# A change to a kernel

A Trainium2 kernel in Tile. Each change is traced through the code before it is run; then its result is given, and at the end why.

## The inputs

From the reference program:

~~~python
D_MODEL = 1024
BATCH = 1
SEQ = 512
DEPTH = 1
N_MIXERS = 2
NORM_EPS = 1e-6
ADA_STD = 0.5
MLA_HEADS = 8
Q_LORA = 256
KV_LORA = 256
QK_NOPE = 128
QK_ROPE = 64
V_HEAD = 128
ROPE_THETA = 10000.0
Q_BLOCK = 128
MLA_SCALE = (QK_NOPE + QK_ROPE) ** -0.5
MLA_IN_DIM = Q_LORA + KV_LORA + QK_ROPE
SSM_INNER = 2 * D_MODEL
SSM_HEAD_DIM = 64
SSM_HEADS = SSM_INNER // SSM_HEAD_DIM
SSM_GROUPS = 8
SSM_HPG = SSM_HEADS // SSM_GROUPS
SSM_STATE = 128
SSM_CONV = 4
SSM_CONV_DIM = SSM_INNER + 2 * SSM_GROUPS * SSM_STATE
SSM_IN_DIM = SSM_INNER + SSM_CONV_DIM + SSM_HEADS
SSM_CHUNK = 128
N_EXPERTS = 32
TOP_K = 4
EXPERT_FF = D_MODEL
SWIGLU_LIMIT = 7.0
SWIGLU_ALPHA = 1.702
MOE_BLOCK = 256
kernel_name = "hybrid_mla_ssd_moe_adaln"
~~~

The reference program's inputs, by name, type and shape:

~~~text
x: float32 [1, 512, 1024]
c: float32 [1, 1024]
positions: int32 [1, 512]
w_mod: float32 [1, 1024, 6144]
b_mod: float32 [1, 6144]
g_mix_norm: float32 [1, 1024]
g_ffn_norm: float32 [1, 1024]
mla_w_in: float32 [1, 1024, 576]
mla_g_q: float32 [1, 256]
mla_g_kv: float32 [1, 256]
mla_w_q_up: float32 [1, 256, 1536]
mla_w_kv_up: float32 [1, 256, 2048]
mla_w_out: float32 [1, 1024, 1024]
ssm_w_in: float32 [0, 1024, 6176]
ssm_conv_w: float32 [0, 4, 4096]
ssm_conv_b: float32 [0, 4096]
ssm_dt_bias: float32 [0, 32]
ssm_a_log: float32 [0, 32]
ssm_d: float32 [0, 32]
ssm_g_norm: float32 [0, 2048]
ssm_w_out: float32 [0, 2048, 1024]
moe_w_router: float32 [1, 1024, 32]
moe_b_router: float32 [1, 32]
moe_w_gate_up: float32 [1, 32, 1024, 2048]
moe_b_gate_up: float32 [1, 32, 2048]
moe_w_down: float32 [1, 32, 1024, 1024]
moe_b_down: float32 [1, 32, 1024]
g_final: float32 [1024]
~~~

## The kernel

This version passes the check below. Parts that the changes do not touch are left out, as marked.

~~~python
import math
from contextlib import ExitStack
import numpy as np
import concourse.bass as bass
import concourse.tile as tile
from concourse import mybir
from concourse._compat import with_exitstack
FT = mybir.dt.float32
FR = mybir.dt.float32r
BF = mybir.dt.bfloat16
I32 = mybir.dt.int32
U32 = mybir.dt.uint32
AF = mybir.ActivationFunctionType
OP = mybir.AluOpType
PSUM = bass.MemoryType.PSUM
DRAM = bass.MemoryType.DRAM
S, D, H = 512, 1024, 8
NT, KD = S // 128, D // 128
E, K, F = 32, 4, 1024
# ... lines 20 to 33 stand in the diff
    c = np.zeros((128, NCONST), np.float32)
    p = np.arange(128)
    c[:, C_ID:C_ID + 128] = np.eye(128)
    c[:, C_MASK:C_MASK + 128] = np.where(p[:, None] >= p[None, :], 0.0, -1e30)
    c[:, C_TRI:C_TRI + 128] = p[:, None] < p[None, :]
    c[:, C_DUP:C_DUP + 128] = p[:, None] % 64 == p[None, :] % 64
    for b in range(4):
        sel = p[:, None] == 32 * b + p[None, :] % 32
        c[:, C_SELC + 128 * b:C_SELC + 128 * (b + 1)] = sel
        c[:, C_SELS + 128 * b:C_SELS + 128 * (b + 1)] = np.where(p[None, :] % 64 < 32, -1.0, 1.0) * sel
    inv = np.float32(1.0) / (10000.0 ** (np.arange(0, 64, 2) / 64)).astype(np.float32)
# ... lines 45 to 54 left out
def trunk(ctx, tc, a, out, dbg=None):
    nc = tc.nc
    V, A, PE, G, SY = nc.vector, nc.scalar, nc.tensor, nc.gpsimd, nc.sync
    dbg = dbg or {}
    pool = lambda st, name, bufs=1, **kw: st.enter_context(tc.tile_pool(name=name, bufs=bufs, **kw))
    const = pool(ctx, "const")
    ring = pool(ctx, "ring", RING1)
    wide = pool(ctx, "wide", NH, reuse_waits="tile")
    dram = pool(ctx, "dram", space=DRAM)
    ctx.enter_context(tc.manual_schedule())
    def high(src, hi, lo):
        A.activation(hi, src, AF.Copy)
    def low(src, hi, lo):
        V.tensor_tensor(lo, src, hi.bitcast(FT), OP.subtract)
# ... lines 69 to 71 left out
    def mm3(ps, w, x, start, stop):
        PE.matmul(ps, w[0], x[0], start=start, stop=False)
        PE.matmul(ps, w[0], x[1], start=False, stop=False)
        PE.matmul(ps, w[1], x[0], start=False, stop=stop)
    def rsqrt_steps(st, name, v):
        n = v.shape[1]
        y = st.tile([128, n], FT, name=name + "y")
        t = st.tile([128, n], FT, name=name + "t")
        yield V.tensor_scalar(y.bitcast(I32), v.bitcast(I32), -0.5, float(0x5f3759df), op0=OP.mult, op1=OP.add)
# ... lines 81 to 89 left out
        yield V.tensor_scalar(t, y, y, v, op0=OP.mult, op1=OP.mult)
        yield V.tensor_scalar(t, t, -1.0 / 8192, 3.0 / 32, op0=OP.mult, op1=OP.add)
        yield V.tensor_tensor(v, t, y, OP.mult)
    def rsqrt(st, name, v):
        for _ in rsqrt_steps(st, name, v):
            pass
    cst = const.tile([128, 512], FT, name="cst")
    ident = cst[:, C_ID:C_ID + 128]
    ones = const.tile([128, 1], FT, name="ones")
# ... lines 99 to 106 stand in the diff
    ab = ExitStack()
    abp = pool(ab, "abp", side="right")
    qk = pool(ab, "qk", 2, side="right")
    p1 = pool(ph1, "p1")
    w1 = pool(ph1, "w1", 2)
    q1 = pool(ph1, "q1", 3, space=PSUM)
    q1l = pool(ph1, "q1l", space=PSUM)
    AX = mybir.AxisListType.X
    ct = p1.tile([128, KD], FT, name="ct")
# ... lines 116 to 118 left out
    pos = p1.tile([128, 128], I32, name="pos")
# ... lines 120 to 123 left out
    SY.dma_start(cst, a["consts"][:, :512])
    sel = p1.tile([128, NCONST - 512], FT, name="sel")
# ... lines 126 to 132 left out
    NQ = KD // 2
# ... lines 134 to 149 left out
    A.activation(cond, ct, AF.Silu)
# ... lines 151 to 159 left out
    ts = lambda o, i, c0, c1, **kw: step(V.tensor_scalar, o, i, c0, c1, **kw)
    sub = lambda o, n, c: step(V.scalar_tensor_tensor, o, n, -c, r, op0=OP.mult, op1=OP.add)
    step(V.tensor_copy, r, pos)
    ts(r, r, small[:, 28:29], None, op0=OP.mult)
    ts(n1, r, 1.0 / big, MAGIC, op0=OP.mult, op1=OP.add)
    ts(n1, n1, MAGIC, None, op0=OP.subtract)
# ... lines 166 to 168 left out
    ts(n2, n2, 0.5 / math.pi, MAGIC, op0=OP.mult, op1=OP.add)
    ts(n2, n2, MAGIC, None, op0=OP.subtract)
    for n, c in ((n2, ds[0]), (n1, cs[3]), (n1, cs[4]), (n2, ds[1]), (n1, cs[5]), (n2, ds[2])):
        sub(r, n, c)
    ts(r, r, lim, -lim, op0=OP.min, op1=OP.max)
    ts(n1, r, -1.0, None, op0=OP.mult)
    step(V.tensor_tensor, n1, n1, r, OP.max)
    ts(n1, n1, -1.0, math.pi / 2, op0=OP.mult, op1=OP.add)
    step(A.activation, n2, r, AF.Sin)
    step(A.activation, n1, n1, AF.Sin)
# ... lines 179 to 183 left out
    xnT = p1.tile([128, KD, S], FT, name="xnT")
    junk = xnT[:, 0:2].rearrange("p a b -> p (a b)")
    for t in range(NT):
        A.activation(junk, xt[:, t], AF.Square, accum_out=ss[:, t:t + 1])
    some_rot(12)
    for i in range(2):
        v = ss[:, 2 * i:2 * i + 2]
        V.tensor_scalar(v, v, 1.0 / D, EPS, op0=OP.mult, op1=OP.add)
        for _ in rsqrt_steps(p1, f"rx{i}", v):
            some_rot(min(1, len(rot) - 2))
    m0 = p1.tile([128, 2, KD], FT, name="m0")
# ... lines 195 to 198 left out
    def modulate_first(c):
        acc[c] = w1.tile([128, 512], FT, name="acc"), w1.tile([128, 512], FT, name="acc2")
        for k in range(POOL_ROWS):
            A.activation(row(c, k) if k else acc[c][1], row(c, k), AF.Copy, scale=cond[:, k:k + 1])
            if k:
                G.tensor_tensor(acc[c][1], acc[c][1], row(c, k), OP.add)
    def modulate(c, k0=POOL_ROWS, k1=KD):
# ... lines 206 to 212 left out
    def shift_scale(c):
        pm = q1.tile([128, S], FT, name="pt")[:, :4]
        for i in range(4):
            q = slice(i * 128, (i + 1) * 128)
            PE.matmul(pm[:, i:i + 1], acc[c][0][:, q], ones, start=True, stop=True)
        k = slice(2 * c, 2 * c + 2)
        V.tensor_tensor(m0[:, :, k], pm.rearrange("p (s k) -> p s k", s=2), bT[:, :, k], OP.add)
        V.scalar_tensor_tensor(m0[:, 1, k], m0[:, 1, k], 1.0, gmix[:, k], op0=OP.add, op1=OP.mult)
    def scale_x(t):
        A.activation(xt[:, t], xt[:, t], AF.Copy, scale=ss[:, t:t + 1])
    def turn_xn(t, g):
        pt = q1.tile([128, S], FT, name="pt")
        for k in range(4):
            PE.transpose(pt[:, k * 128:(k + 1) * 128], xt[:, t, (4 * g + k) * 128:(4 * g + k + 1) * 128], ident)
        return xnT[:, 4 * g:4 * g + 4, t * 128:(t + 1) * 128], pt.rearrange("p (k s) -> p k s", k=4)
    def turned(t, o, i):
        if t < 2:
            V.tensor_copy(o, i)
        else:
            A.activation(o, i, AF.Copy)
# ... lines 233 to 246 left out
    def mod_parts(groups, accs, bufs, load=mod_load):
        for g in groups:
            even, odd = macc[g] = [accs.tile([128, D], FT, name=n, bufs=bufs) for n in ("even", "odd")]
            for k in range(0, KD, 2):
                w = load(g, k)
                x, y = w[:, :D], w[:, D:]
                A.activation(x if k else even, x, AF.Copy, scale=cond[:, k:k + 1])
# ... lines 254 to 263 left out
    more = [mod_parts((0, 1, 2, 3), abp, 2)]
    def fill(n=1):
        for _ in range(n):
# ... lines 267 to 280 left out
    def rotary_tables():
        for src, c, dst in ((n1, C_SELC, CC), (n2, C_SELS, SS)):
            pt = q1.tile([128, S], FT, name="pt")
# ... lines 284 to 291 left out
    def w_low(k, E=V):
# ... lines 293 to 357 left out
    A.activation(p1.tile([128, 1], FT, name="warm"), ones, AF.Exp)
# ... lines 359 to 364 left out
    half = slice(0, 64), slice(64, 128)
# ... lines 366 to 374 left out
        ps = q1.tile([128, S], FT, name="pt")[:, :4]
# ... lines 376 to 394 left out
    new = lambda: q1.tile([128, S], FT, name="pt")
# ... lines 396 to 405 left out
    sums = square_sums(1)
    for _ in norms(1, *sums):
# ... lines 408 to 429 left out
    ps = new()
# ... lines 431 to 440 left out
    ps = pl[next(free)]
# ... lines 442 to 448 left out
    for _ in zip(range(6), steps):
        pass
    turned_low(turned_q, 1)
    for _ in steps:
# ... lines 453 to 457 left out
    gt = stay.tile([128, D], FT, name="gt")
    bt = stay.tile([128, NBIAS], FR, name="bt")
# ... lines 460 to 506 left out
        ps = qP.tile([128, S], FT, name="prod")
# ... lines 508 to 517 left out
    def split_wo(k, new, E=V):
# ... lines 519 to 556 left out
    def turn(h):
# ... lines 558 to 573 left out
        ps = qS.tile([128, S], FT, name="s") if h == H - 1 else qO.tile([128, S], FT, name="o")
# ... lines 575 to 585 left out
    def bias_gt():
# ... lines 587 to 589 left out
        G.tensor_tensor(gt[0:1], gt[0:1], b, OP.add)
        yield
    def mod_row(i):
        for n in range(2):
            c = slice(n * 512, (n + 1) * 512)
            ps = qP.tile([128, 512], FT, name="prod")
            PE.matmul(ps, ones.to_broadcast([128, 128]), macc[i][0][:, c], start=True, stop=True)
# ... lines 597 to 610 left out
    for h in range(H):
# ... lines 612 to 614 left out
        turn(h)
# ... lines 616 to 635 left out
        if h == H - 2:
            for g in range(4):
                load_wo(g)
            split_wo(0, new_wide, G)
# ... lines 640 to 654 left out
        if h == H - 2:
            add_bias = bias_gt()
            next(add_bias)
            split_wo(1, new_wide, G)
# ... lines 659 to 674 left out
    again = dict(reuse_waits="tile")
    r4s = ExitStack()
    ringr = pool(ctx, "ringr", side="right", **again)
    r4 = pool(r4s, "r4", side="right", **again)
    p3s = ExitStack()
    p3 = pool(p3s, "p3", **again)
    w3 = pool(p3s, "w3", 2, **again)
    u3 = pool(p3s, "u3", 2, **again)
    q3y = pool(p3s, "q3y", 2, space=PSUM, **again)
    q3t = pool(p3s, "q3t", 2, space=PSUM, **again)
    q3s = ExitStack()
    q3l = pool(q3s, "q3l", 1, space=PSUM, side="right", **again)
    tl = lambda name, *s, dt=FT: r4.tile([128, *s], dt, name=name)
    bc = lambda x, *s: x.to_broadcast([128, *s])
    AX = mybir.AxisListType.X
    NP = NT * K
    g2 = w3.tile([128, D], FT, name="g2", bufs=1)
    G.dma_start(g2, a["rows"][:, 4096:5120].to_broadcast([128, D]))
    iota = tl("iota", 128)
    G.iota(iota, pattern=[[1, 128]], base=0, channel_multiplier=0, allow_small_or_imprecise_dtypes=True)
    atiro = tl("atiro", E)
    G.iota(atiro, pattern=[[-1, E]], base=E - 1, channel_multiplier=0, allow_small_or_imprecise_dtypes=True)
    tokid = tl("tokid", NT, K)
    G.iota(tokid, pattern=[[128, NT], [0, K]], base=-512, channel_multiplier=1, allow_small_or_imprecise_dtypes=True)
    pid = tl("pid", 1)
    G.iota(pid, pattern=[[0, 1]], base=512, channel_multiplier=1, allow_small_or_imprecise_dtypes=True)
# ... lines 701 to 704 left out
    for k in range(4, KD):
        split_wo(k, lambda: p3.tile([128, 2048], FR, name="wo", bufs=4))
    load_x(0)
    load_x(1)
    raw_bias = ring_load(a["biases"], NBIAS)
    nring = [0]
    rings = [ring] * RING1 + [ringr] + [oring] * NT
    def chunk(dt=FT):
        i = nring[0] % NRING
        nring[0] += 1
        return rings[i].tile([128, 2048], dt, name="ring")
    def load(kind, j, src, raw, on=SY):
        c = 4 * kind + j if kind < 2 else 4 + 2 * kind + j
        on.dma_start(raw, src(c))
        return raw
    def source(b):
        if b < E:
            if b < ST:
                return lambda c: a["w_ex"][E - 1 - b, c]
            if b not in who:
                who[b] = expert(se[0:1, b:b + 1])
# ... lines 726 to 728 left out
    who, raws = {}, {}
    slots = []
    for b in range(NEXP):
        slots += [(b, 0, j) for j in range(4)]
        if b:
            slots += [(b - 1, 3, j) for j in range(2)]
        slots += [(b, 1, j) for j in range(4)] + [(b, 2, j) for j in range(2)]
    slots += [(NEXP - 1, 3, j) for j in range(2)]
    ahead = slots[:AHEAD] + slots[AHEAD + 1:]
    for s in ahead[:RING1 + 1]:
        raws[s] = load(*s[1:], source(s[0]), chunk())
    two = lambda n, dt: (const.tile([128, w], dt, name=n + str(w)) for w in (ST, NB))
    selx, selx2 = two("selx", FR)
    for p in range(0, 128, 32):
        V.tensor_copy(selx[p:p + 32, :ST], cst[0:32, :ST])
    tri = tl("tri", 128, dt=BF)
    V.tensor_copy(tri, cst[:, C_TRI:C_TRI + 128])
    oneb = tl("oneb", 128, dt=BF)
    V.memset(oneb, 1.0)
    ys, us = {}, {}
    def parts_at(t):
        return ((0, 512), (512, 1024)) if t + 1 < NT else ((0, 512), (512, 768), (768, 1024))
    def out_proj(t, hooks):
        y = ys[t] = [q3y.tile([128, 512], FT, name=f"y{n % 2}")[:, :c1 - c0] for n, (c0, c1) in enumerate(parts_at(t))]
        steps = [(n, k) for k in range(KD) for n in range(2)] if t == 0 else [(n, k) for n in range(len(y)) for k in range(KD)]
        for i, (n, k) in enumerate(steps):
            for f in hooks.get(i, ()):
                f()
            for s, part in ((0, 0), (0, 1), (1, 0)):
                PE.matmul(y[n], oT[t][:, s, k], wo[k][part][:, slice(*parts_at(t)[n])], start=k == s == part == 0,
                          stop=k == KD - 1 and s == 1)
    kept = [[0, []] for _ in range(3)]
# ... lines 761 to 763 left out
            return k[1][-1]
        k[0] += 1
        return k[1][(k[0] - 1) % n]
    ws, split_already, spl = {}, set(), []
    new_part = new_wide, lambda: spl[0].tile([128, 2048], FR, name="wL", bufs=NL)
    def prepare(slots, src, halves=(0, 1)):
        for s in slots:
            keep = s[0] >= E
# ... lines 772 to 779 stand in the diff
                (high, low)[i](raws[s], *ws[s])
    lgs = tl("lgs", NT, E)
    m8 = tl("m8", NT, 8)
    i8 = tl("i8", NT, 8, dt=U32)
    ex = tl("ex", NT, K)
    oh = tl("oh", NT, K, E)
    picked = tl("picked", NT, E, dt=BF)
    gate = tl("gate", NT, K)
    gs = tl("gs", NT, 2)
    sl = tl("sl", NT, K)
    val = tl("val", NT, K)
# ... lines 791 to 795 left out
    def turn_u(u, c0, c1):
        n = (c1 - c0) // 128
        pt = q3t.tile([128, 4, 128], FT, name="pt")
        for k in range(n):
            PE.transpose(pt[:, k], u[:, c0 + k * 128:c0 + (k + 1) * 128], ident)
        hTs[c0] = w3.tile([128, 4, 128], FT, name="hT")
        A.activation(hTs[c0][:, :n], pt[:, :n], AF.Copy)
    def router(ps, c0, c1):
        for k in range(c0 // 128, c1 // 128):
            PE.matmul(ps, hTs[c0][:, k - c0 // 128], wr[:, k], start=k == 0, stop=k == KD - 1)
    def residual(t, n):
        if n == 0:
            us[t] = xr[t], w3.tile([128, D], FT, name="x1")
        u, x1 = us[t]
        c = slice(*parts_at(t)[n])
        V.tensor_tensor(x1[:, c], ys[t][n], modr[0][:, c], OP.mult)
        V.tensor_tensor(x1[:, c], x1[:, c], u[:, c], OP.add)
        V.tensor_tensor(u[:, c], x1[:, c], modr[2][:, c], OP.mult)
        A.activation(ys[t][n], x1[:, c], AF.Square, scale=1.0 / 32, accum_out=s2[:, t, n:n + 1])
        if c.stop == D and t + 1 < NT:
            G.dma_start(accd[t * 128:(t + 1) * 128], x1)
# ... lines 817 to 824 left out
    def finish(t):
        u, r = us[t][0], s2[:, t, 3:4]
        A.activation(g2, u, AF.Copy, scale=r)
        G.tensor_tensor(g2, g2, modr[1], OP.add)
        G.dma_start(h2d[t * 128:(t + 1) * 128], g2)
        if t + 2 < NT:
            load_x(t + 2)
    def finish_last(t, n):
        c = slice(n * 512, (n + 1) * 512)
        u, r = us[t][0][:, c], s2[:, t, 3:4]
        if n == 0:
            A.activation(u, u, AF.Copy, scale=r)
            G.tensor_tensor(u, u, modr[1][:, c], OP.add)
        else:
            V.scalar_tensor_tensor(u, u, r, modr[1][:, c], op0=OP.mult, op1=OP.add)
    def row_gt(ps, n):
        PE.matmul(ps, ones.to_broadcast([128, 128]), gt[:, n * 512:(n + 1) * 512], start=True, stop=True)
        return lambda: A.activation(gt[:, n * 512:(n + 1) * 512], ps, AF.Copy)
    def pos(t):
        return pm[:, 256 + 32 * t:288 + 32 * t]
    def choose(t):
# ... lines 846 to 848 left out
        V.tensor_copy(ex[:, t], i8[:, t, :K])
        V.tensor_tensor(oh[:, t], bc(ex[:, t, :, None], K, E), bc(atiro[:, None, :], K, E), OP.is_equal)
        with nc.allow_low_precision("zeros and ones"):
            V.tensor_reduce(picked[:, t], oh[:, t].rearrange("p k e -> p e k"), axis=AX, op=OP.add)
    def weigh(t):
        V.tensor_scalar(gs[:, t, 0:1], m8[:, t, 0:1], -1.0, None, op0=OP.mult)
        A.activation(gate[:, t], m8[:, t, :K], AF.Exp, bias=gs[:, t, 0:1], accum_out=gs[:, t, 1:2])
    def earlier(t):
        for u in range(t):
            PE.matmul(pos(t), oneb, picked[:, u], start=u == 0, stop=False)
        PE.matmul(pos(t), tri, picked[:, t], start=t == 0, stop=True)
    ohp = {}
    def place(t):
        ohc = r4.tile([128, 2, K, E], FT, name="ohc", bufs=2)
        mine = r4.tile([128, K, E], FT, name="mine", bufs=2)
        ohs = r4.tile([128, K, 128], FT, name="ohs", bufs=2)
        V.tensor_tensor(mine, oh[:, t], bc(pos(t)[:, None, :], K, E), OP.mult)
        V.tensor_reduce(sl[:, t], mine, axis=AX, op=OP.add)
        V.tensor_tensor(val[:, t], tokid[:, t], sl[:, t], OP.subtract)
        V.tensor_tensor(ohs if t + 1 < NT else ohs.bitcast(FR), bc(sl[:, t, :, None], K, 128), bc(iota[:, None, :], K, 128), OP.is_equal)
        ohv = ohc[:, 0] if t + 1 < NT else r4.tile([128, K, E], FR, name="ohv")
        V.tensor_tensor(ohv, oh[:, t], bc(val[:, t, :, None], K, E), OP.mult)
        ohp[t] = ohs, ohc, ohv
    def share(t):
        V.reciprocal(gs[:, t, 1:2], gs[:, t, 1:2])
        G.tensor_scalar(gate[:, t], gate[:, t], gs[:, t, 1:2], None, op0=OP.mult)
        G.tensor_tensor(ohp[t][1][:, 1], oh[:, t], bc(gate[:, t, :, None], K, E), OP.mult)
    def tabulate(t):
        ohs, ohc, _ = ohp[t]
        for k in range(K):
            PE.matmul(tab, ohs[:, k], ohc[:, :, k], start=t == 0 and k == 0, stop=t == NT - 2 and k == K - 1)
    def tabulate_last(kind, ps):
        ohs, ohc, ohv = ohp[NT - 1]
        for k in range(K):
            PE.matmul(ps, ohs[:, k] if kind else ohs[:, k].bitcast(FR), ohc[:, 1, k] if kind else ohv[:, k], start=k == 0, stop=k == K - 1)
    V.scalar_tensor_tensor(modr[2], modr[2], 1.0, g2, op0=OP.add, op1=OP.mult)
    pc = pm[:, 128:128 + E]
    out_proj(0, {6: [lambda c=c: turn_u(modr[1], *c) for c in parts_at(0)], 10: [lambda c=c: router(pc, *c) for c in parts_at(0)]})
    V.tensor_tensor(cb, pc, brow, OP.add)
    A.activation(bt, raw_bias[:, :NBIAS], AF.Copy)
    residual(0, 0)
    for p in (32, 96):
        G.tensor_tensor(bt[p:p + 32], raw_bias[p:p + 32, :NBIAS], bt[p:p + 32].bitcast(FT), OP.subtract)
    for t in range(1, NT):
        s = ahead[RING1 + t]
        raws[s] = load(*s[1:], source(s[0]), chunk())
# ... lines 895 to 906 left out
        place(t - 1)
# ... lines 908 to 910 left out
    for c in ((0, 768), (768, 1024)):
        if c[0]:
            residual(t, 2)
        G.dma_start(accd[t * 128:(t + 1) * 128, slice(*c)], us[t][1][:, slice(*c)])
# ... lines 915 to 923 left out
    earlier(t)
    take_gt = row_gt(q3t.tile([128, 4, 128], FT, name="pt").rearrange("p k s -> p (k s)"), 0)
    finish_last(t, 1)
    for n in range(2):
        A.dma_start(h2d[t * 128:(t + 1) * 128, n * 512:(n + 1) * 512], us[t][0][:, n * 512:(n + 1) * 512])
    take_gt()
    p3s.close()
    op_.close()
# ... lines 932 to 947 stand in the diff
    prepare(slots[1:2], source, (0,))
    prepare(slots[2:AHEAD], source, (0,))
    place(t)
    last = q5.tile([128, 2, 512], FT, name="dn")[:, :, :E]
    tabulate_last(0, last[:, 0])
# ... lines 953 to 958 stand in the diff
    V.tensor_tensor(tabs, tabs, last, OP.add)
    V.tensor_copy(gates, tabs[:, 1, :ST])
    prepare(slots[AHEAD:AHEAD + 1], source, (0,))
    split_already.add((slots[AHEAD], 0))
    q3s.close()
    NX = NB - E
    xe = const.tile([128, NX + 1], I32, name="xe")
    se = const.tile([128, E], I32, name="se")
    late = [[]]
    def rest_of_routing(new_psum):
        r6 = pool(r4s, "r6", side="right", **again)
        f32 = lambda n, *s: r6.tile([128, *s], FT, name=n)
        at_once = [2]
        def do(f):
            if len(late[-1]) >= at_once[0]:
                late.append([])
            late[-1].append(f)
        def wait():
            late.extend([[], []])
        op = lambda f, *x, **kw: do(lambda: f(*x, **kw))
        tt = lambda o, x, y, o_: op(V.tensor_tensor, o, x, y, o_)
        ts = lambda o, x, c0, c1, **kw: op(V.tensor_scalar, o, x, c0, c1, **kw)
# ... lines 981 to 989 stand in the diff
            for t in range(NT):
                PE.matmul(p[:, 0, :E], oneb, picked[:, t], start=t == 0, stop=t == NT - 1)
        do(count)
        wait()
# ... lines 994 to 1028 stand in the diff
        op(V.tensor_copy, cu0, ne)
        cu = (cu0, cu1)
        for i, d in enumerate((1, 2, 4, 8, 16)):
            s, o = cu[i % 2], cu[(i + 1) % 2]
            op(V.tensor_copy, o[:, :d], s[:, :d])
# ... lines 1034 to 1051 stand in the diff
        st(n0, jj, 1.0, eb1, OP.is_equal, OP.mult)
# ... lines 1053 to 1059 stand in the diff
        tabx = f32("tabx", 2, NX)
        def slots_of(t):
            held_psum["ohs"] = r4.tile([128, K, 128], FT, name="ohs", bufs=2)
            V.tensor_tensor(held_psum["ohs"], bc(sl2[:, K * t:K * t + K, None], K, 128), bc(iota[:, None, :], K, 128), OP.is_equal)
        def table(t):
            p = held_psum[t] = new_psum()[:, 0, :2 * NX].rearrange("p (a x) -> p a x", a=2)
            for k in range(K):
                PE.matmul(p, held_psum["ohs"][:, k], ohx[:, 0:2, K * t + k], start=k == 0, stop=k == K - 1)
        for t in range(NT):
            do(lambda t=t: slots_of(t))
            wait()
            do(lambda t=t: table(t))
            wait()
            if t:
                do(lambda t=t: V.tensor_tensor(tabx, tabx, held_psum[t], OP.add))
            else:
# ... lines 1076 to 1082 stand in the diff
        tt(x0, bc(excl[:, None, :], NX, E), it, OP.is_le)
        tt(x1, bc(incl[:, None, :], NX, E), it, OP.is_gt)
        tt(x0, x0, x1, OP.mult)
        tt(x0, x0, bc(iota[:, None, :E], NX, E), OP.mult)
        xef = f32("xef", NX)
        rd(xef, x0)
        ts(xe[:, :NX], xef, -1.0, E - 1.0, op0=OP.mult, op1=OP.add)
        op(V.tensor_copy, xe[:, NX:], incl[:, E - 1:])
        ts(selx2[0:32, E:], xef[0:32], pid[0:32, 0:1], -512.0, op0=OP.subtract, op1=OP.is_equal)
        for p in (32, 64, 96):
            op(V.tensor_copy, selx2[p:p + 32, E:], selx2[0:32, E:].bitcast(FT))
    qt5 = pool(q5s, "qt5", 2, space=PSUM, side="right", **again)
    xT, aT = {}, {}
    rowtok = {}
    twin = {s: E + i for i, s in enumerate(TWICE)}
    XB = E + len(TWICE)
    m5 = []
    def col(early, late, b):
        return (early if b < ST else late)[:, b:b + 1]
    def new_rows(b):
        rowtok[b] = g4.tile([128, D], FT, name="row")
    def new_xT(b):
        xT[b] = [(m5[0] if b in twin.values() else m4).tile([128, KD, 128], FR, name=n) for n in ("xH", "xL")]
# ... lines 1106 to 1114 stand in the diff
            pt = qt5.tile([128, 4, 128], FT, name="pt")
# ... lines 1116 to 1125 stand in the diff
        if b >= XB:
            return ("ga", "gb", "ga")[kind]
        if b in twin:
# ... lines 1129 to 1137 stand in the diff
            start(b, kind, place)
# ... lines 1139 to 1144 stand in the diff
                for i in range(2):
                    PE.matmul(ps[:, i], xx[:, kk], ww[:, k, i], start=False, stop=last)
# ... lines 1147 to 1152 stand in the diff
        A.activation(g, g, AF.Silu, scale=1.702)
        V.tensor_scalar(u, ps[:, 1], 7.0, -7.0, op0=OP.min, op1=OP.max)
        gl[b, half] = g, u
    def act2(b, half):
        g, u = gl[b, half]
        V.scalar_tensor_tensor(g, u, 1.0, g, op0=OP.add, op1=OP.mult)
# ... lines 1159 to 1169 stand in the diff
            if half == 0:
                at[b] = m4.tile([128, 4, 4, 128], FR, name="a")
            h, l = at[b][:, 2 * half], at[b][:, 2 * half + 1]
        A.activation(h, pt, AF.Copy, scale=1.0 / 1.702)
        V.scalar_tensor_tensor(l, pt, 1.0 / 1.702, h.bitcast(FT), op0=OP.mult, op1=OP.subtract)
# ... lines 1175 to 1180 stand in the diff
                             in_=y, in_offset=None, compute_op=OP.add)
    def run(slots, src, after, coming=()):
        coming = slots[AHEAD:] + list(coming)
        for i, (b, kind, j) in enumerate(slots):
            w = [x.rearrange("p (k s c) -> p k s c", k=2, s=2) for x in ws.pop((b, kind, j))]
            both = [(b, None)] + ([(twin[b], b)] if b in twin else [])
            for x, place in both[::-1] if kind == 3 else both:
                product(x, kind, j, w, place)
            todo = after(b, kind, j)
# ... lines 1190 to 1198 left out
    def after(b, kind, j):
        first, then = [], []
        at = (kind, j)
        blocks = lambda b: [b] + ([twin[b]] if b in twin else [])
        each = lambda fs, b, *x: [lambda f=f, c=c: f(c, *x) for c in blocks(b) for f in fs]
        if at == (0, 1):
            if b:
                then += each((act3, act4), b - 1, 1)
        if at == (0, 3):
            first += each((act1, act2), b, 0)
        if at == (1, 0):
            if b:
                first += [lambda: put(b - 1)]
        if at == (1, 1):
            then += each((act3, act4), b, 0)
        if at == (1, 3):
# ... lines 1215 to 1219 left out
        if at == (2, 0) and b + 2 < NEXP:
            first += each((gather,), b + 2)
        if at == (2, 0) and b + 1 in twin:
            then += [lambda: turn_x(twin[b + 1])]
        if at == (2, 0) and b == NEXP - 1:
            first += each((act3, act4), b, 1)
        if at == (3, 1):
            if b in twin:
                first += [lambda: put(twin[b])]
# ... lines 1229 to 1235 stand in the diff
        split_already.add((s, 1))
        G.tensor_tensor(ws[s][1], raws[s], ws[s][0].bitcast(FT), OP.subtract)
    rest_of_routing(lambda: qt5.tile([128, 4, 128], FT, name="pt"))
    def expert(at):
        r = nc.values_load(at, engines=[mybir.EngineType.SP], min_val=0, max_val=E - 1)
        return lambda c: a["w_ex"][bass.ds(r, 1), c].rearrange("o p c -> (o p) c")
    def xslots(b):
        return [(b, k, i) for k in (0, 1) for i in range(4)] + [(b, k, i) for k in (2, 3) for i in range(2)]
    start(0, 0)
# ... lines 1245 to 1250 stand in the diff
    r4s.close()
    m5.append(pool(mo, "m5", side="right", **again))
    run(slots[cut:], source, after)
    spare = lambda n: [c[:, i * D:(i + 1) * D] for c in [chunk() for _ in range(n)] for i in range(2)]
    *xx, gf, yf = spare(3)
    parts = chunk(FR)
    yHL = [[parts[:, (2 * n + i) * 512:(2 * n + i + 1) * 512] for i in range(2)] for n in range(2)]
    SY.dma_start(gf, a["rows"][:, 5120:6144].to_broadcast([128, D]))
    def so_far():
        for t in range(NT):
            SY.dma_start(xx[t], accd[t * 128:(t + 1) * 128])
    so_far()
    tok = m5[0].tile([128, S], FT, name="aL0")
    G.iota(tok, pattern=[[1, S]], base=0, channel_multiplier=0, allow_small_or_imprecise_dtypes=True)
    whose = m5[0].tile([128, S], FR, name="aH0")
    sf = m5[0].tile([128, 4 + 2 * NT], FT, name="sf")
    last = NEXP - 1
    V.tensor_copy(sf[:, 0:1], col(to, to2, last))
    V.tensor_scalar(whose, tok, sf[:, 0:1], None, op0=OP.is_equal)
    for i in range(2):
        new_rows(XB + i)
    last_y = g4.tile([128, D], FT, name="row")
    new_xT(XB)
    for b in range(XB + 1, NB):
        if b > XB + 1:
            rowtok[b] = rowtok[b - 2]
        xT[b] = xT[XB]
    while len(kept[0][1]) < XRING:
        kept[0][1].append(chunk())
    for k, new, c in zip(kept[1:], new_part, (NH, NL)):
        while len(k[1]) < c:
            k[1].append(new())
    nx = nc.values_load(xe[0:1, NX:NX + 1], min_val=0, max_val=NX)
    def xafter(b, kind, j):
        first, then = [], []
        at = (kind, j)
        if at == (0, 0) and b + 1 < NB - 1:
            first = [lambda: gather(b + 1)]
        if at == (0, 3):
            first = [lambda: act1(b, 0), lambda: act2(b, 0)]
        if at == (1, 1):
            then = [lambda: act3(b, 0), lambda: act4(b, 0)]
        if at == (1, 3):
            first = [lambda: act1(b, 1), lambda: act2(b, 1)]
        if at == (2, 0):
            if b + 1 < NB - 1:
                first += [lambda: turn_x(b + 1)]
            first += [lambda: act3(b, 1), lambda: act4(b, 1)]
        if at == (3, 1):
# ... lines 1300 to 1302 left out
    for b in range(XB, NB - 1):
        conds.enter_context(tc.If(nx > b - XB))
        if b == XB:
            conds.callback(so_far)
            gather(b)
            prepare(xslots(b)[:AHEAD], source)
            turn_x(b)
        run(xslots(b), source, xafter, xslots(b + 1)[:AHEAD] if b + 1 < NB - 1 else [])
# ... lines 1311 to 1314 left out
    for n in range(2):
        c = slice(n * 512, (n + 1) * 512)
        V.scalar_tensor_tensor(yf[:, c], ps_of[last, 2][:, n], col(gates, gates2, last), gt[:, c], op0=OP.mult, op1=OP.mult)
        A.activation(yHL[n][0], yf[:, c], AF.Copy)
    for n in range(2):
        V.tensor_tensor(yHL[n][1], yf[:, n * 512:(n + 1) * 512], yHL[n][0].bitcast(FT), OP.subtract)
    q5s.close()
    q6 = pool(fs, "q6", space=PSUM, **again)
    ps = {(t, n): q6.tile([128, 512], FT, name=f"p{t}{n}") for t in (0, 1, 3, 2) for n in range(2)}
    for h in range(2):
        for n in range(2):
            for t in (2 * h, 2 * h + 1):
                for part in range(2):
                    PE.matmul(ps[t, n], whose[:, t * 128:(t + 1) * 128], yHL[n][part], start=part == 0, stop=part == 1)
    def add(t, n):
        c = slice(n * 512, (n + 1) * 512)
        V.tensor_tensor(xx[t][:, c], xx[t][:, c], ps[t, n], OP.add)
    def sum_of(t, n):
        c = slice(n * 512, (n + 1) * 512)
        add(t, n)
        A.activation(yy[t][:, c], xx[t][:, c], AF.Square, scale=1.0 / 32, accum_out=sf[:, 4 + 4 * n + t:5 + 4 * n + t])
        if n and t % 2:
            G.tensor_tensor(xx[t], xx[t], gf, OP.mult)
    rs = {}
    def norm_of(h, *meanwhile):
        v, w = (sf[:, 4 + 4 * n + 2 * h:6 + 4 * n + 2 * h] for n in range(2))
        V.scalar_tensor_tensor(v, v, EPS, w, op0=OP.add, op1=OP.add)
        meanwhile = list(meanwhile)
        for _ in rsqrt_steps(f1, f"rf{h}", v):
# ... lines 1344 to 1348 left out
    def send(t, parts):
        for n in range(parts):
            c = slice(n * D // parts, (n + 1) * D // parts)
            if t % 2:
                A.activation(yy[t][:, c], xx[t][:, c], AF.Copy, scale=rs[t])
# ... lines 1354 to 1365 left out
    mo.close()
def layout(i):
    f = lambda n: np.asarray(i[n])
    cols = lambda v: v.reshape(-1, 128).T
    w_in = f("mla_w_in")[0]
    q = f("mla_w_q_up")[0].reshape(256, 4, 2, 192)
    kv = f("mla_w_kv_up")[0].reshape(256, 4, 2, 256)
    flat = lambda v: v.reshape(256, 4, -1)
    up = np.concatenate([
        flat(q[..., :128]), flat(q[..., 128:]),
        flat(np.concatenate([q[..., 160:], q[..., 128:160]], -1)),
        flat(kv[..., :128]), flat(kv[..., 128:])], -1)
# ... lines 1378 to 1396 stand in the diff
    from concourse.bass_utils import run_bass_kernel_spmd
    nc = bacc.Bacc("TRN2", target_bir_lowering=False, num_devices=1)
    arrays, aps = {}, {}
    for name, v in layout(inputs).items():
        v = np.ascontiguousarray(v)
        arrays[f"in_{name}"] = v
        aps[name] = nc.dram_tensor(f"in_{name}", v.shape, mybir.dt.from_np(v.dtype), kind="ExternalInput").ap()
    out = nc.dram_tensor("out_0", (S, D), FT, kind="ExternalOutput").ap()
# ... lines 1405 to 1407 left out
    return r.results[0]["out_0"].reshape(1, S, D)
~~~

## The check

Each version is built for the chip and then run in the instruction-level simulator with its race detector on. The run must end, and the outputs must be finite and agree with the reference within bounds. A version can fail by a data race, a semaphore race, a deadlock, NaN or inf, wrong values, a read of memory that it has not written, or a refusal by the build. The simulator fills memory that was never written with NaN and refuses most reads of bytes that still belong to an earlier tile. Tile gives a tile its slot at its first write; tiles of one tag take their slots in the order in which the code first writes them, while other ready work may be reordered; a deadlock over slots is found when the kernel is built.

## Change 1, to the kernel above

~~~diff
--- before.py
+++ after.py
@@ -20,14 +20,17 @@
 EPS = 1e-6
 SCALE = 192 ** -0.5
 MAGIC = 12582912.0
-NB = E + 16
+NB = E + 20
 NEXP = E
 ST = 3
 TWICE = (10, 20)
+SMALL = (3, 5, 7, 9, 11, 13, 15, 17, 19, 21, 22, 24, 26, 28, 30)
+LARGE = tuple(p for p in range(ST, E) if p not in SMALL + TWICE)
+BY_COUNT = TWICE + LARGE + SMALL
 NBIAS = (2 * F + D) // 2
-RING1, RING2, NH, NL, AHEAD = 5, 1, 4, 3, 3
-NRING = RING1 + 1 + NT + RING2
-XRING = 7
+RING1, NH, NL, AHEAD = 5, 4, 3, 3
+NRING = RING1 + 1 + NT
+XRING = 6
 C_ID, C_MASK, C_TRI, C_DUP, C_SELC, C_SELS, C_INVF = 0, 128, 256, 384, 512, 1024, 1536
 NCONST = 1544
 def constants():
@@ -99,8 +102,9 @@
     identb = const.tile([128, 128], BF, name="identb")
     maskb = const.tile([128, 128], BF, name="maskb")
     cond = const.tile([128, KD], FT, name="cond")
-    brow = const.tile([128, E], FT, name="brow")
-    G.dma_start(brow, a["rows"][:, 6144:6176].to_broadcast([128, E]))
+    brow = const.tile([128, 2 * E], FT, name="brow")
+    G.dma_start(brow, a["rows"][:, 6144:6208].to_broadcast([128, 2 * E]))
+    brow, rank_at = brow[:, :E], brow[:, E:]
     h2d = dram.tile([S + 128, D], FT, name="h2d")
     accd = dram.tile([S + 128, D], FT, name="accd")
     ph1 = ExitStack()
@@ -772,8 +776,8 @@
             if s not in ws:
                 if s not in raws:
                     raws[s] = load(*s[1:], src(s[0]), held(chunk, kept[0], XRING) if keep else chunk())
-                ws[s] = [None, None]
-            for i in halves:
+                ws[s] = [raws[s]] if s[0] in SMALL else [None, None]
+            for i in halves if s[0] not in SMALL else ():
                 if (s, i) in split_already:
                     continue
                 ws[s][i] = held(new_part[i], kept[1 + i], (NH, NL)[i]) if keep else new_part[i]()
@@ -932,16 +936,15 @@
     mo = ExitStack()
     g4 = pool(mo, "g4", 3, **again)
     m4 = pool(mo, "m4", **again)
+    keep = pool(mo, "keep", **again)
     spl.append(pool(mo, "spl", **again))
-    ring2 = pool(mo, "ring2", RING2, **again)
     q5s = ExitStack()
     q5 = pool(q5s, "q5", 1, space=PSUM, **again)
-    rings += [ring2] * RING2
     def load_next(s, on):
         raws[s] = load(*s[1:], source(s[0]), chunk(), on)
     s = slots[AHEAD]
     raws[s] = load(*s[1:], source(s[0]), m4.tile([128, 2048], FT, name="a"))
-    load_next(ahead[NRING - 2], A)
+    load_next(ahead[NRING - 1], A)
     weigh(t)
     tabs = tl("tabs", 2, E)
     A.activation(tabs, tab, AF.Copy)
@@ -953,6 +956,10 @@
     share(t)
     gates, gates2 = two("gates", FT)
     to, to2 = two("to", I32)
+    toS, gatesS = keep.tile([128, E], I32, name="toS"), keep.tile([128, E], FT, name="gatesS")
+    pidS = keep.tile([128, 1], FT, name="pidS")
+    diag = keep.tile([128, 128], FT, name="diag")
+    gtS = keep.tile([128, 512], FT, name="gtS")
     V.scalar_tensor_tensor(to, tabs[:, 0, :ST], pid[:, 0:1], last[:, 0, :ST], op0=OP.add, op1=OP.add)
     tabulate_last(1, last[:, 1])
     prepare(slots[:2], source, (1,))
@@ -981,9 +988,11 @@
         st = lambda o, x, c, y, o0, o1: op(V.scalar_tensor_tensor, o, x, c, y, op0=o0, op1=o1)
         rd = lambda o, x: op(V.tensor_reduce, o, x, axis=AX, op=OP.add)
         flat = lambda x: x.rearrange("p t k -> p (t k)")
-        cnt, ne, cu0, cu1, excl, key, turn, nd, rest, fix = (f32(n, E) for n in ("cnt", "ne", "cu0", "cu1", "excl", "key", "turn", "nd", "rest", "fix"))
+        cnt, ne, cu0, cu1, excl, key, turn, rank, rest, fix = (f32(n, E) for n in ("cnt", "ne", "cu0", "cu1", "excl", "key", "turn", "rank", "rest", "fix"))
+        second, shift = key, f32("shift", E)
+        here, work = f32("here", E, E), f32("work", E, E)
+        tabp = f32("tabp", 2, E)
         jj, n0, eb, sl2, eb1 = (f32(n, NP) for n in ("jj", "n0", "eb", "sl2", "eb1"))
-        top, two, tmp, mv = f32("top", 8), f32("two", 2, E), f32("tmp", 2, E), f32("mv", 4)
         held_psum = {}
         def count():
             p = held_psum["count"] = new_psum()
@@ -994,35 +1003,37 @@
         do(lambda: V.tensor_copy(cnt, held_psum["count"][:, 0, :E]))
         st(key, iota[:, :E], -1.0 / 64, cnt, OP.mult, OP.add)
         op(V.memset, key[:, :ST], -1.0)
-        op(V.max, top, key)
+        tt(work, bc(key[:, None, :], E, E), bc(key[:, :, None], E, E), OP.is_gt)
+        rd(rank, work)
+        tt(here, bc(rank[:, None, :], E, E), bc(rank_at[:, :, None], E, E), OP.is_equal)
+        tt(work, here, bc(iota[:, None, :E], E, E), OP.mult)
+        rd(turn, work)
+        ts(se, turn, -1.0, E - 1.0, op0=OP.mult, op1=OP.add)
         for i in range(2):
-            ts(two[:, i], key, top[:, i:i + 1], None, op0=OP.is_equal)
-        tt(tmp, two, bc(iota[:, None, :E], 2, E), OP.mult)
-        rd(mv[:, 0:2], tmp)
-        tt(rest, two[:, 0], two[:, 1], OP.add)
-        now = iota[:, :E]
-        for i, s in enumerate(TWICE):
-            here = two[:, 0] if i == 0 else key
-            if i:
-                ts(key, now, mv[:, 1:2], None, op0=OP.is_equal)
-            st(nd, iota[:, :E], float(s), here, OP.is_equal, OP.subtract)
-            ts(mv[:, 2:3], now[:, s:s + 1], mv[:, i:i + 1], -1.0, op0=OP.subtract, op1=OP.mult)
-            st(turn, nd, mv[:, 2:3], now, OP.mult, OP.add)
-            now = turn
-            tt(tmp, tabs, bc(here[:, None, :], 2, E), OP.mult)
-            rd(mv[:, 2:4], tmp)
-            tt(mv[:, 2:4], mv[:, 2:4], tabs[:, :, s], OP.subtract)
-            tt(tmp, bc(nd[:, None, :], 2, E), bc(mv[:, 2:4, None], 2, E), OP.mult)
-            tt(tabs, tabs, tmp, OP.add)
-        ts(se, turn, -1.0, E - 1.0, op0=OP.mult, op1=OP.add)
-        ts(to2[:, :E], tabs[:, 0], pid[:, 0:1], None, op0=OP.add)
-        op(V.tensor_copy, gates2[:, :E], tabs[:, 1])
+            tt(work, here, bc(tabs[:, i, None, :], E, E), OP.mult)
+            rd(tabp[:, i], work)
+        ts(to2[:, :E], tabp[:, 0], pid[:, 0:1], None, op0=OP.add)
+        op(V.tensor_copy, gates2[:, :E], tabp[:, 1])
+        def twice():
+            p = held_psum["twice"] = new_psum()
+            PE.matmul(p[:, 0, :2 * E], cst[0:64, C_DUP:C_DUP + 128], tabp[0:64].rearrange("p a e -> p (a e)"), start=True, stop=True)
+        do(twice)
+        wait()
+        ts(pidS, pid, 575.5, -127.0, op0=OP.is_gt, op1=OP.mult)
+        st(pidS, pid, 2.0, pidS, OP.mult, OP.add)
+        do(lambda: V.tensor_scalar(toS, held_psum["twice"][:, 0, :E], 2.0, pidS[:, 0:1], op0=OP.mult, op1=OP.add))
+        do(lambda: V.tensor_copy(gatesS, held_psum["twice"][:, 0, E:2 * E]))
         ts(selx2[0:32, :E], turn[0:32], pid[0:32, 0:1], -512.0, op0=OP.subtract, op1=OP.is_equal)
         for p in (32, 64, 96):
             op(V.tensor_copy, selx2[p:p + 32, :E], selx2[0:32, :E].bitcast(FT))
         at_once[0] = 2
+        ts(rest, rank, 1.5, None, op0=OP.is_lt)
+        ts(second, rank, 1.0, None, op0=OP.is_equal)
+        ts(shift, rank, len(TWICE + LARGE) - 0.5, 64.0, op0=OP.is_gt, op1=OP.mult)
+        op(V.memset, shift[:, :ST], 0.0)
+        tt(cnt, cnt, shift, OP.add)
         ts(ne, cnt, 128.0, None, op0=OP.is_gt)
-        for m in (256.0, 384.0):
+        for m in (256.0, 384.0, 512.0):
             st(ne, cnt, m, ne, OP.is_gt, OP.add)
         tt(ne, ne, rest, OP.subtract)
         ts(ne, ne, 0.0, None, op0=OP.max)
@@ -1034,18 +1045,19 @@
             tt(o[:, d:], s[:, d:], s[:, :E - d], OP.add)
         incl = cu1
         tt(excl, incl, ne, OP.subtract)
-        st(fix, excl, 1.0, two[:, 1], OP.add, OP.subtract)
+        st(fix, excl, 1.0, second, OP.add, OP.subtract)
         tt(fix, fix, rest, OP.mult)
         tt(cu0, excl, rest, OP.subtract)
+        s1 = f32("s1", NP)
         for t in range(NT):
             mine = r4.tile([128, K, E], FT, name="mine", bufs=2)
-            for o, x in ((eb, cu0), (eb1, fix)):
+            for o, x in ((eb, cu0), (eb1, fix), (s1, shift)):
                 tt(mine, oh[:, t], bc(x[:, None, :], K, E), OP.mult)
                 rd(o[:, t * K:(t + 1) * K], mine)
-        s1 = flat(sl)
+        tt(s1, s1, flat(sl), OP.add)
         ts(jj, s1, 127.5, None, op0=OP.is_gt)
         ts(n0, jj, 100.0, -99.0, op0=OP.mult, op1=OP.add)
-        for m in (255.5, 383.5):
+        for m in (255.5, 383.5, 511.5):
             st(jj, s1, m, jj, OP.is_gt, OP.add)
         tt(eb, eb, jj, OP.add)
         tt(eb, eb, n0, OP.add)
@@ -1053,7 +1065,7 @@
         tt(eb, eb, n0, OP.subtract)
         st(sl2, jj, -128.0, s1, OP.mult, OP.add)
         tt(flat(val), flat(tokid), sl2, OP.subtract)
-        ohx = f32("ohx", 3, NP, NX)
+        ohx = here.rearrange("p a b -> p (a b)")[:, :3 * NP * NX].rearrange("p (a n x) -> p a n x", a=3, n=NP)
         tt(ohx[:, 2], bc(eb[:, :, None], NP, NX), bc(iota[:, None, :NX], NP, NX), OP.is_equal)
         for i, x in enumerate((val, gate)):
             tt(ohx[:, i], ohx[:, 2], bc(flat(x)[:, :, None], NP, NX), OP.mult)
@@ -1076,7 +1088,7 @@
                 do(lambda: V.tensor_copy(tabx, held_psum[0]))
         ts(to2[:, E:], tabx[:, 0], pid[:, 0:1], None, op0=OP.add)
         op(V.tensor_copy, gates2[:, E:], tabx[:, 1])
-        x0, x1 = (r4.tile([128, K, 128], FT, name="ohs", bufs=2).rearrange("p k s -> p (k s)").rearrange("p (x e) -> p x e", x=NX) for _ in range(2))
+        x0, x1 = here[:, :NX], work[:, :NX]
         past2 = f32("past2", NX)
         ts(past2, iota[:, :NX], -2.0, None, op0=OP.add)
         it = bc(past2[:, :, None], NX, E)
@@ -1106,9 +1118,23 @@
     def gather(b):
         if b < XB:
             new_rows(b)
+        if b in SMALL:
+            rowtok[b] = rowtok[b][:, :512]
+            G.indirect_dma_start(out=rowtok[b], out_offset=None, in_=h2d.rearrange("s (q c) -> (s q) c", q=2),
+                                 in_offset=bass.IndirectOffsetOnAxis(ap=toS[:, b:b + 1], axis=0))
+            return
         G.indirect_dma_start(out=rowtok[b], out_offset=None, in_=h2d,
                              in_offset=bass.IndirectOffsetOnAxis(ap=col(to, to2, b), axis=0))
     def turn_x(b):
+        if b in SMALL:
+            pt = qt5.tile([128, 4, 128], FT, name="pt")
+            for k in range(4):
+                PE.transpose(pt[:, k], rowtok[b][:, k * 128:(k + 1) * 128], ident)
+            xT[b] = m4.tile([128, KD, 128], FR, name="xH").bitcast(FT)[:, :4]
+            A.activation(xT[b], pt, AF.Copy)
+            sel2[b] = m4.tile([128, 128], FR, name="sel2")
+            V.tensor_scalar(sel2[b], diag, selx2[:, b:b + 1].bitcast(FT), None, op0=OP.mult)
+            return
         if b < XB:
             new_xT(b)
         for g in range(2):
@@ -1116,10 +1142,20 @@
             for k in range(4):
                 PE.transpose(pt[:, k], rowtok[b][:, (4 * g + k) * 128:(4 * g + k + 1) * 128], ident)
             split(pt, xT[b][0][:, 4 * g:4 * g + 4], xT[b][1][:, 4 * g:4 * g + 4])
-    def bias(ps, b, cols):
-        for i, c in enumerate(cols):
-            r = slice(0, 64) if c < NBIAS else slice(64, 128)
-            PE.matmul(ps[:, i], col(selx, selx2, b)[r].to_broadcast([64, 128]), bt[r, c % NBIAS:c % NBIAS + 512], start=True, stop=False)
+    sel2 = {}
+    def bias(ps, b, kind):
+        c = min(kind, 2) * 512
+        if b in SMALL:
+            PE.matmul(ps[:, 0], sel2[b], bt[:, c:c + 512], start=True, stop=False)
+            return
+        for q in range(2):
+            r = slice(64 * q, 64 * q + 64)
+            w = col(selx, selx2, b)[r].to_broadcast([64, 128])
+            if kind == 2:
+                PE.matmul(ps[:, q], w, bt[r, c:c + 512], start=True, stop=False)
+            else:
+                for i in range(2):
+                    PE.matmul(ps[:, i, q * 256:q * 256 + 256], w, bt[r, c + i * 256:c + i * 256 + 256], start=q == 0, stop=False)
     def bank(b, kind):
         if b in twin.values():
             return ("gb", "gb", "ga")[kind]
@@ -1129,9 +1165,8 @@
             return ("ga", "ga", "dn")[kind]
         return (("gb", "ga", "dn") if b - 1 in twin else ("ga", "gb", "dn"))[kind]
     def start(b, kind, place=None):
-        c = (0, 512, 2 * F)[kind]
         ps_of[b, kind] = q5.tile([128, 2, 512], FT, name=bank(b, kind))
-        bias(ps_of[b, kind], b if place is None else place, (c, c + (F if kind < 2 else 512)))
+        bias(ps_of[b, kind], b if place is None else place, kind)
     def product(b, kind, j, w, place=None):
         n = (4, 4, 2, 2)[kind]
         if (b, kind) not in ps_of and kind < 3:
@@ -1139,6 +1174,15 @@
         ps = ps_of[b, min(kind, 2)]
         for k in range(2):
             kk = 2 * j + k
+            if b in SMALL:
+                for q in range(2):
+                    r = slice(64 * q, 64 * q + 64)
+                    if kind < 2:
+                        x, c, o = xT[b][:, kk % 4, kk // 4 * 64:kk // 4 * 64 + 64], w[0][:, k, :, q * 256:q * 256 + 256], ps[r, 0].rearrange("p (s c) -> p s c", s=2)
+                    else:
+                        x, c, o = aT[b, kind - 2][:, k, 64 * j:64 * j + 64], w[0][:, k, q], ps[r, 0]
+                    PE.matmul(o, x, c, start=False, stop=j == n - 1 and k == 1 and kind != 2)
+                continue
             x = xT[b] if kind < 2 else aT[b, kind - 2]
             end = j == n - 1 and k == 1 and kind != 2
             for xx, ww, last in ((x[0], w[0], False), (x[0], w[1], False), (x[1], w[0], end)):
@@ -1147,6 +1191,13 @@
     ps_of, gl, pts, at = {}, {}, {}, {}
     def act1(b, half):
         ps = ps_of[b, half]
+        if b in SMALL:
+            g, u = (m4.tile([128, 512], FT, name=n)[:, :256] for n in "gu")
+            V.tensor_scalar(g, ps[:, 0, :256], 7.0, None, op0=OP.min)
+            A.activation(g, g, AF.Silu, scale=1.702)
+            V.tensor_scalar(u, ps[:, 0, 256:], 7.0, -7.0, op0=OP.min, op1=OP.max)
+            gl[b, half] = g, u
+            return
         g = m5[0].tile([128, 4, 128], FR, name="aL1").bitcast(FT).rearrange("p k s -> p (k s)") if b in twin.values() else m4.tile([128, 512], FT, name="g")
         u = m4.tile([128, 512], FT, name="u")
         V.tensor_scalar(g, ps[:, 0], 7.0, None, op0=OP.min)
@@ -1159,11 +1210,17 @@
     def act3(b, half):
         g, u = gl[b, half]
         pt = qt5.tile([128, 4, 128], FT, name="pt")
-        for k in range(4):
+        for k in range(2 if b in SMALL else 4):
             PE.transpose(pt[:, k], g[:, k * 128:(k + 1) * 128], ident)
         pts[b, half] = pt
     def act4(b, half):
         pt = pts[b, half]
+        if b in SMALL:
+            if half == 0:
+                at[b] = m4.tile([128, 4, 4, 128], FR, name="a").bitcast(FT)
+            aT[b, half] = at[b][:, half, :2]
+            A.activation(aT[b, half], pt[:, :2], AF.Copy, scale=1.0 / 1.702)
+            return
         if b in twin.values():
             h, l = (m5[0].tile([128, 4, 128], FR, name=f"a{n}{half}") for n in "HL")
         else:
@@ -1175,6 +1232,12 @@
         aT[b, half] = (h, l)
     def put(b):
         y = g4.tile([128, D], FT, name="row") if b < XB else last_y
+        if b in SMALL:
+            y = y[:, :512]
+            V.scalar_tensor_tensor(y, ps_of[b, 2][:, 0], gatesS[:, b:b + 1], gtS, op0=OP.mult, op1=OP.mult)
+            G.indirect_dma_start(out=accd.rearrange("s (q c) -> (s q) c", q=2), out_offset=bass.IndirectOffsetOnAxis(ap=toS[:, b:b + 1], axis=0),
+                                 in_=y, in_offset=None, compute_op=OP.add)
+            return
         A.activation(y, ps_of[b, 2].rearrange("p a b -> p (a b)"), AF.Copy, scale=col(gates, gates2, b))
         G.tensor_tensor(y, y, gt, OP.mult)
         G.indirect_dma_start(out=accd, out_offset=bass.IndirectOffsetOnAxis(ap=col(to, to2, b), axis=0),
@@ -1229,7 +1292,6 @@
         return first, then
     gather(0)
     gather(1)
-    load_next(ahead[NRING - 1], G)
     load_next(ahead[NRING], G)
     for s in slots[2:AHEAD]:
         ws[s][1] = new_part[1]()
@@ -1245,6 +1307,11 @@
     take_gt = row_gt(q5.tile([128, 2, 512], FT, name="gb")[:, 0], 1)
     turn_x(0)
     take_gt()
+    for q in range(2):
+        r = slice(64 * q, 64 * q + 64)
+        G.tensor_copy(gtS[r], gt[r, q * 512:q * 512 + 512])
+        G.memset(diag[r], 0.0)
+        G.memset(diag[r, r], 1.0)
     cut = slots.index((TWICE[0] - 2, 1, 0))
     run(slots[:cut], source, after, slots[cut:cut + AHEAD])
     assert not late
@@ -1378,19 +1445,22 @@
     small = np.concatenate([cols(f("b_mod")[0, :2048]), cols(f("g_mix_norm")[0]), cols(f("mla_g_q")[0]),
                             cols(f("mla_g_kv")[0]), constants()[:, C_INVF:C_INVF + 1]], 1)
     w_mod = f("w_mod")[0]
-    bias = np.concatenate([f("moe_b_gate_up")[0], f("moe_b_down")[0]], 1)[::-1]
+    bg = f("moe_b_gate_up")[0][::-1].reshape(E, 2, 2, 2, 256).transpose(3, 0, 2, 1, 4).reshape(2, E, 1024)
+    bias = np.concatenate([bg, f("moe_b_down")[0][::-1].reshape(E, 2, 512).transpose(1, 0, 2)], 2)
     w_in = np.concatenate([w_in, w_in[:, 544:], w_in[:, 512:544]], 1)
     gu = f("moe_w_gate_up")[0].reshape(E, 4, 2, 128, 2, 2, 512).transpose(0, 5, 1, 3, 2, 4, 6).reshape(E, 8, 128, 2048)
     dn = f("moe_w_down")[0].reshape(E, 4, 2, 128, 1024).transpose(0, 1, 3, 2, 4).reshape(E, 4, 128, 2048)
+    rank_at = np.full(E, -1, np.float32)
+    rank_at[list(BY_COUNT)] = np.arange(len(BY_COUNT))
     return {
         "x": f("x")[0], "ct": cols(f("c")[0]), "positions": np.repeat(f("positions").reshape(4, 128), 32, 0), "w_mod1": w_mod[:, 2048:].reshape(4, 2, 128, 4, 1024).transpose(3, 0, 2, 1, 4).reshape(4, 4, 128, 2048),
         "small": small, "consts": constants(),
         "w_mod0": w_mod[:, :2048].reshape(2, 4, 128, 2, 4, 256).transpose(4, 0, 2, 1, 3, 5).reshape(8, 128, 2048),
         "w_in": w_in.reshape(4, 2, 128, 640).transpose(0, 2, 1, 3).reshape(4, 128, 1280),
         "up": up.transpose(1, 0, 2), "w_out": f("mla_w_out")[0],
-        "rows": np.concatenate([f("b_mod")[0, 2048:], f("g_ffn_norm")[0], f("g_final"), f("moe_b_router")[0]])[None],
+        "rows": np.concatenate([f("b_mod")[0, 2048:], f("g_ffn_norm")[0], f("g_final"), f("moe_b_router")[0], rank_at])[None],
         "w_router": f("moe_w_router")[0], "w_ex": np.concatenate([gu, dn], 1),
-        "biases": np.concatenate([bias[:, :1536], bias[:, :1536], bias[:, 1536:], bias[:, 1536:]]),
+        "biases": np.concatenate([bias[0], bias[0], bias[1], bias[1]]),
     }
 def kernel(**inputs):
     import concourse.bacc as bacc
~~~

### Trace

1. Hunks in order.
   - Constants: NB 48 to 52, new SMALL/LARGE/BY_COUNT, NRING 11 to 10, XRING 7 to 6.
   - `brow` widens to 64 columns, with `rank_at` as its second half.
   - `prepare` leaves SMALL weights raw.
   - `ring2` goes and pool `keep` arrives (`toS`, `gatesS`, `pidS`, `diag`, `gtS`).
   - `ohx`, `x0` and `x1` alias `here` and `work`.
   - gather, turn_x, bias, product, act1, act3, act4 and put gain a SMALL path with 64 tokens in two halves.
   - `load_next` changes its indices.
   - `layout` reorders the biases and appends `rank_at` to `rows`.

2. Ring counts. `rings` holds 5 + 1 + 4 = 10 entries, equal to NRING. Chunks 0..5 take `ahead[:6]`, t = 1..3 take `ahead[6..8]`, A takes `ahead[9]` and G takes `ahead[10]` in entry 0, whose slot 0 has both halves prepared by then. At the end `spare(3)` takes 3, `parts` 1 and XRING 6, which makes 10. No chunk is taken twice.

3. Ranks. LARGE has 29 - 15 - 2 = 12 members, so BY_COUNT has 29. The keys are `cnt - iota/64`, all distinct and at least -31/64, while places 0..2 hold -1. `rank[a]` counts the b with key[b] > key[a], giving 0..28 for real experts and 29 for the first three. `rank_at` is -1 at places 0..2, so `here` is zero there. `turn` and `tabp` are 0 for those, and `col` uses the early tables for b < ST. Only b >= ST reads these columns. `second` overwrites `key` after its last read on the same engine.

4. Does `shift` match 64 slots? Ranks 14..28 get 64, since len(TWICE + LARGE) - 0.5 = 13.5; the first three are reset to 0. A token in slot 63 becomes 127 and stays in the main block; slot 64 becomes 128 and gives jj = 1, sl2 = 0. Count 65 becomes 129 > 128, one extra block. Even 576, which is 512 plus 64, would be met by the added 512 and 511.5 thresholds. Consistent.

5. `toS`. C_DUP rows 0..63 copy slot m % 64. `pid` is 512 + p. For m < 64, pidS = 2(512 + m). For m >= 64, 2(512 + m) - 127 = 2(512 + m - 64) + 1. Adding twice the table value gives 2·token + q. An empty slot gives 2(512 + s) + q, at most 1151, inside 1280 half rows. No index repeats among the dump rows either.

6. Aliases. `ohx` needs 3·16·20 = 960 of `here`'s 1024 columns. `x0` and `x1` are [128, 20, 32]. `x0` overwrites bytes that PE reads in `table`; that is one tile and a tracked dependency. `table` uses 40 columns of one bank.

7. SMALL arithmetic. Transposed column q·64 + s holds feature q·512 + k·128. `x = xT[b][:, kk % 4, kk // 4 * 64...]` picks that for kk = 0 (k 0, q 0), kk = 4 (k 0, q 1) and kk = 7 (k 3, q 1). Output is [64, 2, 256] into `ps[r, 0]`, one 2 KiB bank. Gate sits in columns 0..255 and up in 256..511, as `act1` reads. Features of aT are half·512 + q·256 + k·128; down chunk 2j + k matches q = j. Operands are fp32 on both sides, through `bitcast(FT)`.

8. Bias layout. `bg` is (q, E, half, gate/up, 256), so column kind·512 + i·256 is right; down sits at 1024. `sel2` is block diagonal, so rows of half q reach only output half q, with start over the whole bank before the accumulating products. In the large path q = 0 starts bank i and clears its bits; q = 1 with start False finds clear bits in columns 256..511 and overwrites. No stale sum is added.

9. Can the large path collide in PSUM? `ps[:, i, q*256:q*256 + 256]` is written by a 64-row operand at partition 0 and another at 64, so two row tiles write one bank and quadrant. Earlier each bank took one such row tile. The Trainium skill's PSUM page says different row tiles may not access one bank at the same time, and Tile gives these only queue order. The order is (q0,i0), (q0,i1), (q1,i0), (q1,i1). The overlapping neighbours q0,i1 and q1,i0 sit in different banks, and the TensorE page says starts and ends keep program order. (q1,i0) follows (q0,i1), which shares the row tile of (q0,i0) and queues behind its stream. (q1,i1) follows the equally long (q1,i0). The interleave separates same-bank streams, but drains leave this open rather than closed.

10. Slot waits. `sel2` has one buffer. Only 21 and 22 are neighbours in SMALL. V may wait for `start(21, 2)`; PE's path there needs raw weights. No cycle shows. The `twice` bank is filled in group 9 and read in group 12; whether two more `pt` tiles come between depends on left-out lines of `run` and `after`.

11. Writers. `toS` is read first by gather(3), around step 20, after group 12 if one group is issued per step. `gtS` and `diag` are written before `run`, after `take_gt`. GpSimd touches only SBUF there. `rows` now reaches 6208, as the load reads. Space: the left side loses 8 KiB of `ring2` and gains about 3.3 KiB; r6 grows by some 5 KiB or more. The total cannot be formed.

12. Weighing. Indices, layouts and ring counts close. The riskiest access is the two row tiles in one bank of step 9, partly covered by the q-outer, i-inner order. After it come the unseen spacing of `pt` and the space total. Nothing certain fails, so a pass is somewhat likelier, with a bank conflict as the main alternative.

Verdict before the run: it passes the check (chance of passing: 60 in 100).

### Result

The version failed with a data race.

~~~text
PsumBankConflict: PSUM bank conflict (core 0): PE WRITE(ga_2631) and the earlier PE WRITE(ga_2631) both use PSUM bank 2, partitions 0-31, and nothing orders them: the earlier instruction is PE instruction #1117 and engine PE is only synchronized with PE instructions through #1112. PSUM collision: two Tensor Engine matmuls from different row tiles (stationary operands at SBUF partitions 0 and 64, tiling mode 64x128) write the same PSUM bank quadrant (partitions 0-127 and 0-127) without ordering. The PE array runs different row tiles of one tiling mode concurrently; on trn2 this is NRT error 1004 (PSUM_COLLISION) at 4 or more fp32 columns per matmul and silently wrong sums at 1-2 columns.
Prior Instruction I-2632 :  PE Matmult out=[dt.float32@ga_2631_set:[[1024, 128], [1, 256]]] in=[dt.float32r@bt_705_set:[[1536, 64], [1, 256]], dt.float32r@selx3_1940_set:[[3, 64], [0, 128]]] start_tensor_calc=True stop_tensor_calc=False tile_size=(64, 128) tile_position=(0, 0) 
Current Instruction I-2634 :  PE Matmult out=[dt.float32@ga_2631_set+256:[[1024, 128], [1, 256]]] in=[dt.float32r@bt_705_set+98304:[[1536, 64], [1, 256]], dt.float32r@selx3_1940_set+192:[[3, 64], [0, 128]]] start_tensor_calc=False stop_tensor_calc=False tile_size=(64, 128) tile_position=(64, 0) 
~~~

## Trying a fix

Step 9 found this fault: its pair (q0,i0), (q1,i0) is #1117 and the current instruction, row tiles at partitions 0 and 64 in bank 2 of `ga_2631`. Separation by i orders nothing; a repair must give each bank one row tile, so bank q should hold half q.

~~~diff
--- before.py
+++ after.py
@@ -1152,9 +1152,5 @@
             r = slice(64 * q, 64 * q + 64)
             w = col(selx, selx2, b)[r].to_broadcast([64, 128])
-            if kind == 2:
-                PE.matmul(ps[:, q], w, bt[r, c:c + 512], start=True, stop=False)
-            else:
-                for i in range(2):
-                    PE.matmul(ps[:, i, q * 256:q * 256 + 256], w, bt[r, c + i * 256:c + i * 256 + 256], start=q == 0, stop=False)
+            PE.matmul(ps[:, q], w, bt[r, c:c + 512], start=True, stop=False)
     def bank(b, kind):
         if b in twin.values():
@@ -1188,5 +1184,8 @@
             for xx, ww, last in ((x[0], w[0], False), (x[0], w[1], False), (x[1], w[0], end)):
                 for i in range(2):
-                    PE.matmul(ps[:, i], xx[:, kk], ww[:, k, i], start=False, stop=last)
+                    o, c = ps[:, i], ww[:, k, i]
+                    if kind < 2:
+                        o, c = o.rearrange("p (s c) -> p s c", s=2), ww[:, k, :, i * 256:i * 256 + 256]
+                    PE.matmul(o, xx[:, kk], c, start=False, stop=last)
     ps_of, gl, pts, at = {}, {}, {}, {}
     def act1(b, half):
@@ -1201,7 +1200,7 @@
         g = m5[0].tile([128, 4, 128], FR, name="aL1").bitcast(FT).rearrange("p k s -> p (k s)") if b in twin.values() else m4.tile([128, 512], FT, name="g")
         u = m4.tile([128, 512], FT, name="u")
-        V.tensor_scalar(g, ps[:, 0], 7.0, None, op0=OP.min)
+        V.tensor_scalar(g.rearrange("p (q c) -> p q c", q=2), ps[:, :, :256], 7.0, None, op0=OP.min)
         A.activation(g, g, AF.Silu, scale=1.702)
-        V.tensor_scalar(u, ps[:, 1], 7.0, -7.0, op0=OP.min, op1=OP.max)
+        V.tensor_scalar(u.rearrange("p (q c) -> p q c", q=2), ps[:, :, 256:], 7.0, -7.0, op0=OP.min, op1=OP.max)
         gl[b, half] = g, u
     def act2(b, half):
~~~

Bank q now gets its bias from the rows of half q alone, in one matmul with start True. The products put gate in its columns 0 to 255 and up in 256 to 511, and `act1` gathers both banks back into feature order, so sums and weights still match. No tile is added. The main risk is a second fault in the small path, which the first run likely never reached: its views of DRAM, slot waits or ordering. Chance of passing: 72 in 100.

The patched version passed the check.

The run bears out the patch as a whole: the conflict is gone and no second fault showed, the small path included. No hunk was tested alone, and the patched version was not run on a chip. This is a cure, since each bias bank now has one row tile. The gate clamp in `act1` now reads both banks, and so waits for both. "must give each bank one row tile" is too strong; real ordering would also do.

## Why change 1 failed

The deciding rule, that matmuls of different row tiles of one tiling mode need ordering within one bank and quadrant, is in the message and the Trainium skill's PSUM page. The old `bias` issued one matmul per bank, which protected these lines.

On a chip, the skill reports error 1004 for such pairs at 4 or more columns, and these have 256. Whether the writes overlap with (q0, i1) between them was not run and is unclear.

The trace in hindsight. Step 9 found the exact pair and the rule, then weakened both with "The overlapping neighbours q0,i1 and q1,i0 sit in different banks". It treated an estimate of stream timing as ordering and admitted that "drains leave this open", and step 12 still forecast a pass because "Nothing certain fails". Step 9 itself had noted that Tile gives "only queue order". The printed loop puts no synchronisation between q=0 and q=1, so the checker's objection followed before the run whatever the spacing.

Step 9 was right that each bank formerly took one such row tile. Step 12 did rank the access as the riskiest, and that contrast should have turned it into a forecast of failure. The recounts in steps 2, 4, 5, 6 and 11 hold: 10 ring chunks, thresholds up to count 576, half-row index 1151 of 1280, 960 of 1024 columns, and about 3.3 KiB with `sel2` included. Step 10's possible `pt` hazard and the space total of step 11 did not stop the patched version, which leaves the two reads of the `twice` bank and the pools unchanged.

To carry over. When a change splits a matmul's contraction into partition halves, list each output's bank and row tile. Two row tiles of one tiling mode on one bank and quadrant need real ordering, and neither program order nor a matmul to another bank between them supplies it.
